# A change to a kernel

A Trainium2 kernel in Tile for eight cores. Each change is traced through the code before it is run; then its result is given, and at the end why.

## The inputs

From the reference program:

~~~python
D_MODEL = 1024
BATCH = 1
SEQ = 1024
DEPTH = 2
DEC_BATCH = 1
DEC_SEQ = 512
PAST_LEN = 128
GRID_W = 64
Q_BLOCK = 128
EPS = 1e-6
ROPE_THETA = 10000.0
NEG_INF = -1e30
A_HEADS = 8
A_HEAD_DIM = 64
DILATED_CONFIGS = ((128, 1), (512, 4), (2048, 16))
MLA_HEADS = 8
MLA_Q_RANK = 256
MLA_KV_RANK = 128
MLA_NOPE_DIM = 64
MLA_ROPE_DIM = 32
MLA_V_DIM = 64
C_HEADS = 16
C_KV_HEADS = 4
C_HEAD_DIM = 64
A_WIDTH = A_HEADS * A_HEAD_DIM
B_WIDTH = MLA_HEADS * MLA_V_DIM
AB_WIDTH = A_WIDTH + B_WIDTH
SPLIT_AB = list(np.cumsum([A_WIDTH, A_WIDTH, A_WIDTH, MLA_Q_RANK, MLA_KV_RANK, MLA_ROPE_DIM]))
IN_AB = 3 * A_WIDTH + MLA_Q_RANK + MLA_KV_RANK + MLA_ROPE_DIM + AB_WIDTH
C_WIDTH = C_HEADS * C_HEAD_DIM
C_KV_WIDTH = C_KV_HEADS * C_HEAD_DIM
SPLIT_C = list(np.cumsum([C_WIDTH, C_KV_WIDTH, C_KV_WIDTH]))
IN_C = C_WIDTH + 2 * C_KV_WIDTH + C_WIDTH
N_EVEN_LAYERS = (DEPTH + 1) // 2
N_ODD_LAYERS = DEPTH // 2
kernel_name = "hybrid_dilated_mla_axial_gqa_encoder"
def setup_float32(seed: int = 0) -> dict:
    key = jax.random.key(0)
    ks = jax.random.split(key, 16)
    def w(k, shape, fan_in):
        return jax.random.normal(k, shape, jnp.float32) * (fan_in ** -0.5)
    def gain(k, shape):
        return 1.0 + 0.05 * jax.random.normal(k, shape, jnp.float32)
    return {
        "x_prompt": jax.random.normal(ks[0], (BATCH, SEQ, D_MODEL), jnp.float32),
        "x_sample": jax.random.normal(ks[1], (DEC_BATCH, DEC_SEQ, D_MODEL), jnp.float32),
        "norm_pre": gain(ks[2], (DEPTH, D_MODEL)),
        "norm_post": gain(ks[3], (DEPTH, D_MODEL)),
        "w_in_ab": w(ks[4], (N_EVEN_LAYERS, D_MODEL, IN_AB), D_MODEL),
        "mla_q_norm": gain(ks[5], (N_EVEN_LAYERS, MLA_Q_RANK)),
        "w_uq": w(ks[6], (N_EVEN_LAYERS, MLA_Q_RANK, MLA_HEADS * (MLA_NOPE_DIM + MLA_ROPE_DIM)), MLA_Q_RANK),
        "mla_kv_norm": gain(ks[7], (N_EVEN_LAYERS, MLA_KV_RANK)),
        "w_ukv": w(ks[8], (N_EVEN_LAYERS, MLA_KV_RANK, MLA_HEADS * (MLA_NOPE_DIM + MLA_V_DIM)), MLA_KV_RANK),
        "w_out_ab": w(ks[9], (N_EVEN_LAYERS, AB_WIDTH, D_MODEL), AB_WIDTH),
        "w_in_c": w(ks[10], (N_ODD_LAYERS, D_MODEL, IN_C), D_MODEL),
        "c_q_norm": gain(ks[11], (N_ODD_LAYERS, C_HEAD_DIM)),
        "c_k_norm": gain(ks[12], (N_ODD_LAYERS, C_HEAD_DIM)),
        "w_out_c": w(ks[13], (N_ODD_LAYERS, C_WIDTH, D_MODEL), C_WIDTH),
    }
def setup_float32(seed=0):
    import zlib
    import numpy as np
    out = dict(_drawn_inputs(seed))
    spreads = {}
    factors = {'mla_q_norm': 3.33}
    for name, (base, spread) in spreads.items():
        noise = np.random.default_rng([zlib.crc32(name.encode()), seed]).standard_normal(out[name].shape)
        drawn = base * np.exp(spread * noise) if base else spread * noise
        out[name] = __import__('jax').numpy.asarray(drawn.astype(out[name].dtype))
    for name, factor in factors.items():
        out[name] = (out[name] * factor).astype(out[name].dtype)
    return out
def setup_inputs():
    return {k: jnp.asarray(v).astype(jnp.bfloat16) for k, v in setup_float32(0).items()}
~~~

## The kernel

This version passes the check below.

~~~python
import contextlib
import numpy as np
import concourse.bass as bass
import concourse.tile as tile
from concourse import mybir
F32, BF16, F16, I32 = mybir.dt.float32, mybir.dt.bfloat16, mybir.dt.float16, mybir.dt.int32
AF = mybir.ActivationFunctionType
ALU = mybir.AluOpType
AX = mybir.AxisListType
GROUPS = [list(range(8))]
EPS = 1e-6
SHARD = ("core_a", "core_b", "hbm")
TOK = ((0, 128), (128, 64))
WARM = 10
def input_shard_spec():
    return {
        "x_prompt": (None, SHARD, None),
        "x_sample": (None, SHARD, None),
    }
def _tables():
    fr = 10000.0 ** (-np.arange(16) / 16.0)
    rope = np.zeros((8, 128, 576), np.float32)
    dist = np.zeros((8, 128, 3, 1280), np.float16)
    p = np.arange(128)
    for c in range(8):
        for t, pos in enumerate((128 * c + p, 64 * c + p)):
            o = 192 * t
            ang = pos[:, None] * fr[None]
            cs, sn = np.cos(ang), np.sin(ang)
            rope[c, :, o + 0 : o + 32] = np.concatenate([cs, cs], 1)
            rope[c, :, o + 32 : o + 64] = np.concatenate([-sn, sn], 1)
            cc, ss = [], []
            for q in (pos // 64, pos % 64):
                a = q[:, None] * fr[None]
                cc += [np.cos(a), np.cos(a)]
                ss += [-np.sin(a), np.sin(a)]
            rope[c, :, o + 64 : o + 128] = np.concatenate(cc, 1)
            rope[c, :, o + 128 : o + 192] = np.concatenate(ss, 1)
        pos = np.concatenate([128 * c + p, 64 * c + p[:64]])
        ang = fr[:, None] * pos[None]
        cs, sn = np.cos(ang), np.sin(ang)
        rope[c, :, 384:576] = np.concatenate([np.ones((64, 192)), cs, cs, -sn, sn], 0)
        kp = 128 * np.arange(8)[None, :] + p[:, None]
        dp = kp[:, :, None] - (128 * c + np.arange(128))[None, None]
        ks = (64 * (p // 16) + p % 16)[:, None] + 16 * np.arange(4)[None]
        ds = ks[:, :, None] - (64 * c + np.arange(64))[None, None]
        d = np.abs(np.concatenate([dp.reshape(128, 1024), ds.reshape(128, 256)], 1))
        mult = (d <= 64).astype(int) + ((d % 4 == 0) & (d <= 256)) + (d % 16 == 0)
        dist[c, :, 0] = -d
        dist[c, :, 1] = mult
        dist[c, :, 2] = np.where(mult > 0, np.log(np.maximum(mult, 1)), -60000.0)
    return rope, dist
class Net:
    def __init__(self, tc, ins, outs, safe):
        self.tc, self.nc, self.ins, self.outs, self.safe = tc, tc.nc, ins, outs, safe
        self.n = 0
        self.par = 0
    def nm(self, s):
        self.n += 1
        return f"{'f' if self.safe else 'k'}{s}_{self.n}"
    def sb(self, shape, dt, tag, bufs=1):
        return self.pool.tile(shape, dt, name=self.nm(tag), tag=tag, bufs=bufs)
    def pb(self, shape=(128, 512), dt=F32):
        return self.psum.tile(list(shape), dt, name=self.nm("b"), tag="b", bufs=4)
    def ps(self):
        return self.psum.tile([128, 1024], F32, name=self.nm("s"), tag="s", bufs=2)
    def acopy(self, out, in_, scale=None):
        if scale is None:
            self.nc.scalar.copy(out, in_)
        else:
            self.nc.scalar.activation(out, in_, AF.Copy, scale=scale)
    def vcopy(self, out, in_, scale=None):
        if scale is None:
            self.nc.vector.tensor_copy(out, in_)
        else:
            self.nc.vector.tensor_scalar(out, in_, scale, None, op0=ALU.mult)
    def filler(self, n):
        z = self.ps()
        for i in range(2 * n):
            self.mm(z[:, 0:256], self.zlhs, self.zrhs)
    def mm(self, out, lhsT, rhs, start=True, stop=True):
        self.nc.tensor.matmul(out, lhsT=lhsT, rhs=rhs, start=start, stop=stop)
    def rstd(self, ms, n, eps=EPS):
        nc = self.nc
        rows = ms.shape[0]
        t = self.sb([rows, n], F32, f"rs_t{n}", 2)
        r = self.sb([rows, n], F32, f"rs_r{n}", 4)
        nc.vector.tensor_scalar(t[:], ms, eps, None, op0=ALU.add)
        nc.gpsimd.tensor_tensor(out=r[:], in0=t[:], in1=self.neghalf[:rows, :n], op=ALU.pow)
        return r
    def regroup(self, out, in_):
        self.nc.gpsimd.tensor_copy(
            out.rearrange("p j (r i) -> p j r i", r=8), in_.rearrange("p r (j i) -> p j r i", j=4)
        )
    @contextlib.contextmanager
    def exchange(self, outs, stream=None):
        with self.tc.collective(
            replica_groups=GROUPS, shared_outs=outs, sems=len(outs), stream=self.nm(stream) if stream else None
        ) as cc:
            i = iter(range(len(outs)))
            def send(out, in_, pattern="R p f -> S p R f"):
                k = next(i)
                inc = cc.remote_dma_broadcast_einops(out, in_, remote_sem=cc.sems[k], repeat=pattern)
                sent = cc.last_trigger
                cc.wait_inc(cc.sems[k], inc, acquire=[out])
                return sent
            yield send
    def after(self, dma, trigger):
        self.tc.add_manual_dep(
            dma.ins, trigger.ins.name,
            mybir.DependencyInfo(mybir.DependencyClass.Sync, mybir.DependencyReason.DATA), reason="send first",
        )
    def expo(self, S, groups, nk, nq, scale=1.0, bias=None):
        nc = self.nc
        P = self.sb([128, 1024], BF16, "P", 3 if self.safe else 4)
        if not self.safe:
            if bias is None:
                nc.scalar.activation(P[:], S[:], AF.Exp, scale=scale)
            else:
                h, o, w, zc = bias
                nc.scalar.activation(P[:], S[:], AF.Exp, scale=scale, accum_out=self.zraw[:, zc : zc + 1])
                pv = P[:].rearrange("p (g k) -> p g k", g=groups)
                nc.vector.tensor_tensor(out=pv, in0=pv, in1=self.E[:, h : h + groups, o : o + w], op=ALU.mult)
            return P
        sb = self.sb([128, 1024], F32, "safe_s", 1)
        nc.vector.tensor_scalar(sb[:], S[:], scale, None, op0=ALU.mult)
        if bias is not None:
            h, o, w, zc = bias
            for g in range(groups):
                b = self.sb([128, 1024], F32, "safe_b", 1)
                nc.vector.scalar_tensor_tensor(
                    b[:, :w], in0=self.dist[:, 0, o : o + w], scalar=float(2.0 ** -(h + g + 1)),
                    in1=self.dist[:, 2, o : o + w], op0=ALU.mult, op1=ALU.add,
                )
                v = sb[:, g * w : (g + 1) * w]
                nc.vector.tensor_tensor(out=v, in0=v, in1=b[:, :w], op=ALU.add)
        for g in range(groups):
            v = sb[:, g * nk * nq : (g + 1) * nk * nq].rearrange("p (k q) -> p k q", k=nk)
            mk = self.sb([128, nq], F32, "safe_mk", 1)
            nc.vector.tensor_reduce(mk[:], v.rearrange("p k q -> p q k"), axis=AX.X, op=ALU.max)
            mt = self.pb()
            nc.tensor.transpose(mt[:nq, :128], mk[:], self.ident32[:])
            m = self.sb([nq, 1], F32, "safe_m", 1)
            nc.vector.tensor_reduce(m[:], mt[:nq, :128], axis=AX.X, op=ALU.max)
            dg = self.sb([nq, nq], F32, "safe_dg", 1)
            nc.vector.tensor_scalar(dg[:], self.ident32[:nq, :nq], m[:, 0:1], None, op0=ALU.mult)
            mb = self.pb()
            nc.tensor.matmul(mb[:, :nq], lhsT=self.ones32[:nq, :], rhs=dg[:], start=True, stop=True)
            mbs = self.sb([128, nq], F32, "safe_mb", 1)
            nc.vector.tensor_copy(mbs[:], mb[:, :nq])
            nc.vector.tensor_tensor(
                out=v, in0=v, in1=mbs[:].unsqueeze(1).to_broadcast([128, nk, nq]), op=ALU.subtract
            )
        nc.scalar.activation(P[:], sb[:], AF.Exp)
        return P
    def normalize(self, o, z, out, zsave=None, gate=None):
        nc = self.nc
        rows, h = z.shape[0], z.shape[1]
        rz = self.sb([rows, h], F32, "rz", 4)
        nc.vector.reciprocal(rz[:], z)
        if gate is not None:
            nc.vector.tensor_scalar(rz[:], rz[:], gate[0], None, op0=ALU.mult)
        nc.vector.tensor_tensor(
            out=out, in0=o, in1=rz[:].unsqueeze(2).to_broadcast([rows, h, 64]), op=ALU.mult
        )
        if gate is not None:
            nc.vector.tensor_tensor(out=out, in0=out, in1=gate[1], op=ALU.mult)
        if zsave is not None:
            nc.vector.tensor_copy(zsave, z)
    def attend(self, units, hooks={}):
        wait = []
        for u, (score, ex, weighted) in enumerate(units):
            S = self.ps()
            score(S)
            P = self.expo(S, **ex)
            if u in hooks:
                hooks[u]()
            wait.append((weighted, P))
            if len(wait) > 2:
                f, p = wait.pop(0)
                f(p)
        for f, p in wait:
            f(p)
    def prompt_units(self, heads, kT, q, v, dst, scale, zs, bias=False, gate=None):
        st = {}
        def unit(i, h):
            def score(S):
                for R in range(8):
                    self.mm(S[:, R * 128 : R * 128 + 128], kT(h, R), q(h))
            def weighted(P):
                if i == 0:
                    st["o"] = self.pb((128, len(heads), 65))
                o = st["o"]
                for R in range(8):
                    self.mm(o[:, i, :], P[:, R * 128 : R * 128 + 128], v(h, R), R == 0, R == 7)
                if i == len(heads) - 1:
                    self.normalize(o[:, :, 0:64], o[:, :, 64], dst, zs, gate)
            ex = dict(groups=1, nk=8, nq=128, scale=scale, bias=(h, 0, 1024, h) if bias else None)
            return score, ex, weighted
        return [unit(i, h) for i, h in enumerate(heads)]
    def sample_unit(self, heads, kT, q, v, dst, scale, zs, bias=None, gate=None):
        def score(S):
            for i, h in enumerate(heads):
                for j in range(4):
                    self.mm(S[:, (i * 4 + j) * 64 : (i * 4 + j) * 64 + 64], kT(h, j), q(h))
        def weighted(P):
            o = self.pb((128, 4, 65))
            for i, h in enumerate(heads):
                for j in range(4):
                    self.mm(o[:64, i, :], P[:, (i * 4 + j) * 64 : (i * 4 + j) * 64 + 64], v(h, j), j == 0, j == 3)
            self.normalize(o[:64, :, 0:64], o[:64, :, 64], dst, zs, gate)
        ex = dict(groups=4, nk=4, nq=64, scale=scale, bias=bias and (heads[0], 1024, 256, bias))
        return score, ex, weighted
    def out_mm(self, yT, w, t, halves=(0, 1), wide=True, ks=range(8), ys=None, ends=(0, 7)):
        o, n = TOK[t]
        if ys is None:
            s = self.ps() if wide else None
            ys = [s[:, half * 512 : half * 512 + 512] if wide else self.pb()[:] for half in halves]
        for y, half in zip(ys, halves):
            for k in ks:
                self.mm(y[:n, :], yT[:, k, o : o + n], w[:, k, half * 512 : half * 512 + 512], k == ends[0], k == ends[1])
        return ys
    def out_norm(self, ys, gpost, xs, t, msx=None, wide=False):
        nc = self.nc
        n = TOK[t][1]
        ss = self.sb([n, 2], F32, f"oss{t}")
        tts = []
        def square(half):
            jk = self.sb([128, 512], BF16, "jk")
            nc.scalar.activation(
                jk[:n, :], ys[half][:n, :], AF.Square, scale=1024.0 ** -0.5, accum_out=ss[:, half : half + 1]
            )
        def gain(half):
            tt = self.sb([128, 512], BF16, "th", 2)
            nc.vector.tensor_tensor(
                out=tt[:n, :], in0=ys[half][:n, :], in1=gpost[:n, half * 512 : half * 512 + 512], op=ALU.mult
            )
            tts.append(tt)
        for f, half in ((square, 0), (square, 1), (gain, 0), (gain, 1)) if wide else ((square, 0), (gain, 0), (square, 1), (gain, 1)):
            f(half)
        ms = self.sb([n, 1], F32, f"oms{t}")
        nc.vector.scalar_tensor_tensor(ms[:], in0=ss[:, 0:1], scalar=EPS, in1=ss[:, 1:2], op0=ALU.add, op1=ALU.add)
        r = self.sb([n, 1], F32, f"orr{t}")
        nc.gpsimd.tensor_tensor(out=r[:], in0=ms[:], in1=self.neghalf[:n, 0:1], op=ALU.pow)
        def add():
            for half in range(2):
                cs = slice(half * 512, half * 512 + 512)
                nc.vector.scalar_tensor_tensor(
                    xs[t][:, cs], in0=tts[half][:n, :], scalar=r[:, 0:1], in1=xs[t][:, cs], op0=ALU.mult, op1=ALU.add
                )
        def squares():
            for half in range(2):
                jk = self.sb([128, 512], BF16, "jk")
                nc.scalar.activation(
                    jk[:n, :], xs[t][:, half * 512 : half * 512 + 512], AF.Square, scale=1024.0 ** -0.5,
                    accum_out=msx[:, half : half + 1],
                )
        return add, squares
    def run(self, tabs, flag_out=None):
        engines = {
            mybir.EngineType.PE, mybir.EngineType.Activation, mybir.EngineType.DVE, mybir.EngineType.Pool,
            mybir.EngineType.SP,
        }
        with self.tc.manual_schedule(engines=engines):
            self.body(tabs, flag_out)
    def body(self, tabs, flag_out):
        nc, tc, ins = self.nc, self.tc, self.ins
        rope_d, dist_d = tabs
        sb, mm = self.sb, self.mm
        wab, wc = ins["w_in_ab"][0], ins["w_in_c"][0]
        xs = [sb([128, 1024], BF16, "xp"), sb([64, 1024], BF16, "xs")]
        nc.sync.dma_start(out=xs[0][:], in_=ins["x_prompt"][0])
        nc.sync.dma_start(out=xs[1][:], in_=ins["x_sample"][0])
        def wslab(w, ap, c0, c1, after=None):
            d = nc.sync.dma_start(out=w, in_=ap.rearrange("(k p) c -> p k c", p=128)[:, :, c0:c1])
            if after is not None:
                self.after(d, after)
        def gload(eng, dst, src):
            eng.dma_start(out=dst, in_=src.rearrange("(k p) -> p k", p=128), allow_slow_non_contiguous=True)
        gcol = sb([128, 4, 8], BF16, "gcol")
        warm = sb([128, 1], F32, "warm")
        nc.vector.memset(warm[:], 0.0)
        nc.scalar.activation(warm[:], warm[:], AF.Exp)
        gload(nc.scalar, gcol[:, 0, :], ins["norm_pre"][0])
        w_lat = sb([128, 8, 416], BF16, "w8")
        wslab(w_lat[:], wab, 1536, 1952)
        wukv = sb([128, 8, 128], BF16, "wukv")
        nc.scalar.dma_start(out=wukv[:], in_=ins["w_ukv"][0].rearrange("p (h c) -> p h c", h=8))
        gload(nc.scalar, gcol[:, 2, 2:3], ins["mla_kv_norm"][0])
        gload(nc.scalar, gcol[:, 2, 0:2], ins["mla_q_norm"][0])
        pid = nc.sync.partition_id()
        rope = sb([128, 576], F32, "rope")
        nc.sync.dma_start(out=rope[:], in_=rope_d[bass.ds(pid, 1)].rearrange("c p f -> p (c f)"))
        self.dist = sb([128, 3, 1280], F16, "dist") if self.safe else sb([128, 2, 1280], F16, "gMk")
        nd = 3 if self.safe else 2
        nc.sync.dma_start(
            out=self.dist[:], in_=dist_d[bass.ds(pid, 1)].rearrange("c p t f -> p (c t) f")[:, 0:nd, :]
        )
        w_qkv = sb([128, 3, 8, 512], BF16, "w24")
        w_qa, w_ka, w_va = (w_qkv[:, i] for i in range(3))
        wslab(w_ka, wab, 512, 1024)
        wuq = sb([128, 2, 768], BF16, "wuq")
        nc.sync.dma_start(out=wuq[:], in_=ins["w_uq"][0].rearrange("(k p) c -> p k c", p=128))
        wslab(w_va, wab, 1024, 1536)
        self.neghalf = sb([128, 32], F32, "neghalf")
        nc.gpsimd.memset(self.neghalf[:], -0.5)
        self.ident32 = sb([128, 128], F32, "ident32" if self.safe else "latn0")
        nc.gpsimd.memset(self.ident32[:], 0.0)
        nc.gpsimd.affine_select(
            out=self.ident32[:], in_=self.ident32[:], compare_op=ALU.not_equal, fill=1.0, base=0,
            pattern=[[-1, 128]], channel_multiplier=1,
        )
        self.ident = ident = sb([128, 128], BF16, "ident")
        nc.gpsimd.tensor_copy(ident[:], self.ident32[:])
        krpad = sb([128, 2, 128], BF16, "krpad")
        nc.vector.memset(krpad[:], 0.0)
        qTp = sb([128, 8, 192], BF16, "qTp")
        nc.vector.memset(qTp[:], 0.0)
        self.ones = sb([128, 1], BF16, "ones")
        nc.vector.memset(self.ones[:], 1.0)
        if self.safe:
            self.ones32 = sb([128, 128], F32, "ones32")
            nc.vector.memset(self.ones32[:], 1.0)
        zall = sb([128, 2, 16], F32, "zall")
        nc.vector.memset(zall[:], 1.0)
        self.zraw = sb([128, 10], F32, "zraw")
        nc.vector.memset(self.zraw[:], 1.0)
        sendMk = sb([64, 8, 192], BF16, "sendM")
        sendMv = sb([128, 8, 65], BF16, "sendMv")
        sendR = sb([128, 192], BF16, "sendR")
        sendK = sb([128, 1288], BF16, "sendK")
        sendKv = sendK[:, 768:1288].rearrange("p (h c) -> p h c", h=8)
        sendVs = sb([64, 16, 65], BF16, "sendVs")
        for v in (sendMv[:], sendKv, sendVs[:]):
            nc.vector.memset(v[:, :, 64:65], 1.0)
        wgk = sb([128, 8, 128], BF16, "wgk")
        wg = sb([128, 8, 64], BF16, "wg")
        gM = sb([128, 16448], BF16, "gM")
        gMk = gM[:, 0:12288].rearrange("p (r h q) -> p r h q", r=8, h=8)
        gMv = gM[:, 12288:16448].rearrange("p (r h c) -> p r h c", r=8, h=8)
        gR = sb([128, 8, 192], BF16, "gR")
        gK = sb([128, 8, 1288], BF16, "gK")
        gVs = sb([128, 4, 1040], BF16, "gVs")
        zs = sb([128, 256], BF16, "junk")
        nc.gpsimd.memset(zs[:], 0.0)
        self.zlhs, self.zrhs = zs[:, 0:128], zs[:]
        self.filler(WARM)
        hT = sb([128, 8, 192], BF16, "hT")
        gc32 = sb([128, 4, 8], F32, "gc32")
        xn, rr = [], []
        for t, (o, n) in enumerate(TOK):
            ss = sb([n, 1], F32, f"hss{t}")
            h = sb([n, 1024], BF16, f"xn{t}")
            nc.scalar.activation(h[:], xs[t][:], AF.Square, scale=1024.0 ** -0.5, accum_out=ss[:])
            rr.append(self.rstd(ss[:], 1))
            xn.append(h)
        nc.gpsimd.memset(wgk[:, :, 64:128], 0.0)
        nc.scalar.copy(gc32[:, 2, 0:3], gcol[:, 2, 0:3])
        self.acopy(wgk[:, :, 0:64], wukv[:, :, 0:64], gc32[:, 2, 2:3])
        self.acopy(wg[:], wukv[:, :, 64:128], gc32[:, 2, 2:3])
        tps = []
        for t, (o, n) in enumerate(TOK):
            nc.vector.tensor_scalar(xn[t][:], xs[t][:], rr[t][:, 0:1], None, op0=ALU.mult)
            tp = self.pb((128, 8, 128), BF16)
            for k in range(8):
                nc.tensor.transpose(tp[:, k, :n], xn[t][:, k * 128 : (k + 1) * 128], ident[:n, :n])
            tps.append(tp)
        if not self.safe:
            self.E = sb([128, 8, 1280], BF16, "wE")
        def bias_exp(*hs):
            for h in hs:
                if not self.safe:
                    nc.scalar.activation(self.E[:, h, :], self.dist[:, 0, :], AF.Exp, scale=float(2.0 ** -(h + 1)))
        def bias_mult(*hs):
            for h in hs:
                if not self.safe:
                    nc.vector.tensor_tensor(out=self.E[:, h, :], in0=self.E[:, h, :], in1=self.dist[:, 1, :], op=ALU.mult)
        lps = []
        for t, (o, n) in enumerate(TOK):
            nc.vector.tensor_tensor(
                out=hT[:, :, o : o + n], in0=tps[t][:, :, :n], in1=gcol[:, 0, :].unsqueeze(2).to_broadcast([128, 8, n]),
                op=ALU.mult,
            )
            lp = self.pb()
            lps.append(lp)
            for k in range(8):
                mm(lp[:n, :416], hT[:, k, o : o + n], w_lat[:, k, 0:416], k == 0, k == 7)
        ckvT = sb([128, 192], BF16, "ckvT")
        cqT = sb([128, 2, 192], BF16, "cqT")
        def ka_pair(m, cp):
            kp = self.pb((128, 2, 192))
            for i in range(2):
                for k in range(8):
                    mm(kp[:, i, :], w_ka[:, k, (m + i) * 128 : (m + i + 1) * 128], hT[:, k, :], k == 0, k == 7)
            cp(sendK[:, m * 192 : (m + 2) * 192], kp[:].rearrange("p a b -> p (a b)"))
        rs = []
        for t, (o, n) in enumerate(TOK):
            lp = lps[t]
            ss = sb([n, 2], F32, f"lss{t}")
            jk = sb([128, 512], BF16, "jk")
            nc.scalar.activation(jk[:n, 0:128], lp[:n, 256:384], AF.Square, scale=128.0 ** -0.5, accum_out=ss[:, 1:2])
            nc.scalar.activation(jk[:n, 128:384], lp[:n, 0:256], AF.Square, scale=1.0 / 16.0, accum_out=ss[:, 0:1])
            rs.append(self.rstd(ss[:], 2))
            t1 = sb([n, 32], F32, f"kr1{t}")
            t2 = sb([n, 32], F32, f"kr2{t}")
            rp = rope[:n, 192 * t : 192 * t + 192]
            nc.vector.tensor_tensor(out=t1[:], in0=lp[:n, 384:416], in1=rp[:, 0:32], op=ALU.mult)
            nc.vector.tensor_tensor(out=t2[:, 0:16], in0=lp[:n, 400:416], in1=rp[:, 32:48], op=ALU.mult)
            nc.vector.tensor_tensor(out=t2[:, 16:32], in0=lp[:n, 384:400], in1=rp[:, 48:64], op=ALU.mult)
            nc.vector.tensor_tensor(
                out=krpad[:n, t, 64:128].rearrange("p (a b) -> p a b", a=2), in0=t1[:].unsqueeze(1).to_broadcast([n, 2, 32]),
                in1=t2[:].unsqueeze(1).to_broadcast([n, 2, 32]), op=ALU.add,
            )
        bias_exp(0)
        lns = []
        for t, (o, n) in enumerate(TOK):
            ln = sb([n, 384], BF16, f"latn{t}")
            nc.vector.tensor_scalar(ln[:, 256:384], lps[t][:n, 256:384], rs[t][:, 1:2], None, op0=ALU.mult)
            nc.scalar.activation(ln[:, 0:256], lps[t][:n, 0:256], AF.Copy, scale=rs[t][:, 0:1])
            lns.append(ln)
        wuqx = sb([128, 2, 8, 128], BF16, "wuqx")
        wuqh = wuq[:].rearrange("p k (h c) -> p k h c", h=8)
        def uq_columns(k):
            for d0, s0, n in ((0, 0, 96), (96, 80, 16), (112, 64, 16)):
                self.vcopy(wuqx[:, k, :, d0 : d0 + n], wuqh[:, k, :, s0 : s0 + n], gc32[:, 2, k : k + 1])
        uq_columns(0)
        ka_pair(0, self.acopy)
        for t, (o, n) in enumerate(TOK):
            ln = lns[t]
            tp = self.pb((128, 4, 128), BF16)
            nc.tensor.transpose(tp[:, 0, :n], ln[:, 256:384], ident[:n, :n])
            nc.tensor.transpose(tp[:, 1, :n], krpad[:n, t, :], ident[:n, :n])
            for k in range(2):
                nc.tensor.transpose(tp[:, 2 + k, :n], ln[:, k * 128 : (k + 1) * 128], ident[:n, :n])
            nc.vector.tensor_copy(ckvT[:, o : o + n], tp[:, 0, :n])
            nc.vector.tensor_copy(sendR[64:128, o : o + n], tp[64:128, 1, :n])
            nc.scalar.copy(cqT[:, :, o : o + n], tp[:, 2:4, :n])
        gMkf = gMk[0:64].rearrange("p r h q -> p r (h q)")
        gMvf = gMv.rearrange("p r h c -> p r (h c)")
        qmT = sb([128, 8, 192], BF16, "qmT")
        with self.exchange([gR[64:128], gMvf, gMkf, gK[:], gVs[:]]) as send:
            send(gR[64:128], sendR[64:128])
            for t, (o, n) in enumerate(TOK):
                vp = self.pb()
                mm(vp[:n, :], ckvT[:, o : o + n], wg[:].rearrange("p h c -> p (h c)"))
                dst = sendMv[:] if t == 0 else sendVs[:, 0:8]
                (self.acopy, self.vcopy)[t](dst[:, :, 0:64], vp[:n, :].rearrange("p (h c) -> p h c", h=8))
            sentV = send(gMvf, sendMv[:].rearrange("p h c -> p (h c)"))
            for m in range(0, 8, 2):
                kp = self.pb((128, 2, 192))
                for i in range(2):
                    mm(kp[:, i, :], wgk[:, m + i, :], ckvT[:])
                (self.acopy, self.vcopy)[m // 2 % 2](sendMk[:, m : m + 2, :], kp[0:64])
            sentK = send(gMkf, sendMk[:].rearrange("p h q -> p (h q)"))
            uq_columns(1)
            bias_exp(1, 2)
            for m in range(0, 8, 2):
                qp = self.pb((128, 2, 192))
                for i in range(2):
                    for k in range(2):
                        mm(qp[:, i, :], wuqx[:, k, m + i, :], cqT[:, k, :], k == 0, k == 1)
                nc.vector.tensor_tensor(
                    out=qmT[:, m : m + 2, :], in0=qp[:], in1=rope[:, 384:576].unsqueeze(1).to_broadcast([128, 2, 192]),
                    op=ALU.mult,
                )
            ka_pair(2, self.acopy)
            bias_exp(3, 4)
            for t, (o, n) in enumerate(TOK):
                vp = self.pb()
                for k in range(8):
                    mm(vp[:n, :], hT[:, k, o : o + n], w_va[:, k, :], k == 0, k == 7)
                dst = sendKv if t == 0 else sendVs[:, 8:16]
                self.acopy(dst[:, :, 0:64], vp[:n, :].rearrange("p (h c) -> p h c", h=8))
            send(gK[:], sendK[:])
            send(
                gVs[:], sendVs[:].rearrange("p h c -> p (h c)").rearrange_multi_partition("(j p) f -> j p f", j=4),
                "R j p f -> S (R p) j f",
            )
        bias_exp(5, 6, 7)
        for R in range(8):
            nc.vector.tensor_copy(gMk[64:128, R], gR[64:128, R, :].unsqueeze(1).to_broadcast([64, 8, 192]))
        bias_mult(*range(8))
        wslab(w_qa, wab, 0, 512, sentV)
        w_gate = sb([128, 8, 1024], BF16, "w24")
        wslab(w_gate[:], wab, 1952, 2976, sentK)
        w_o0 = sb([128, 8, 1024], BF16, "w16")
        wslab(w_o0[:], ins["w_out_ab"][0], 0, 1024)
        w_kv1 = sb([128, 8, 512], BF16, "w8")
        wslab(w_kv1[:], wc, 1024, 1536)
        gpost = []
        for l in range(2):
            gpost.append(sb([128, 1024], BF16, f"gpost{l}"))
            nc.sync.dma_start(out=gpost[l][:], in_=ins["norm_post"][l].partition_broadcast(128))
        gload(nc.sync, gcol[:, 1, :], ins["norm_pre"][1])
        gqk = sb([128, 2, 64], BF16, "gqk")
        nc.sync.dma_start(out=gqk[:, 0, :], in_=ins["c_q_norm"][0].partition_broadcast(128))
        nc.sync.dma_start(out=gqk[:, 1, :], in_=ins["c_k_norm"][0].partition_broadcast(128))
        gMs = sb([128, 8, 4, 128], BF16, "gMk")
        gKk = sb([128, 4, 4, 128], BF16, "wuqx")
        for a in range(8):
            self.regroup(gMs[:, a], gMk[:, :, a, 128:192])
        for a in range(4):
            self.regroup(gKk[:, a], gK[:, :, a * 192 + 128 : a * 192 + 192])
        O = [sb([128, 1024], BF16, "xn0"), sb([64, 1024], BF16, "xn1")]
        yT = sb([128, 8, 192], BF16, "sendM")
        gT = sb([128, 8, 192], BF16, "gT")
        mla_scale = 96.0 ** -0.5
        def Oh(t, c0):
            return O[t][:, c0 : c0 + 256].rearrange("p (h c) -> p h c", h=4)
        def qa_pair(m):
            qp = self.pb((128, 2, 192))
            for i in range(2):
                for k in range(8):
                    mm(qp[:, i, :], w_qa[:, k, (m + i) * 128 : (m + i + 1) * 128], hT[:, k, :], k == 0, k == 7)
            v = qTp[:].rearrange("p (m two) q -> p m two q", two=2)
            self.vcopy(v[0:64, m : m + 2, 0, :], qp[0:64], scale=0.125)
            self.vcopy(v[64:128, m : m + 2, 1, :], qp[64:128], scale=0.125)
        def gate_pair(c):
            g = self.pb((128, 2, 192))
            for i in range(2):
                for k in range(8):
                    mm(g[:, i, :], w_gate[:, k, (c + i) * 128 : (c + i + 1) * 128], hT[:, k, :], k == 0, k == 7)
            th = sb([128, 2, 192], F32, "th", 2)[:]
            nc.scalar.activation(th, g[:], AF.Tanh, scale=0.5)
            nc.vector.scalar_tensor_tensor(gT[:, c : c + 2, :], in0=th, scalar=1.0, in1=g[:], op0=ALU.add, op1=ALU.mult)
        heads = [list(range(4 * hg, 4 * hg + 4)) for hg in range(2)]
        units = []
        for hg in range(2):
            units += self.prompt_units(
                heads[hg], lambda h, R: gMk[:, R, h, 0:128], lambda h: qmT[:, h, 0:128],
                lambda h, R: gMv[:, R, h, :], Oh(0, 512 + hg * 256), mla_scale, zall[:, 0, 4 * hg : 4 * hg + 4],
            )
        for hg in range(2):
            units.append(self.sample_unit(
                heads[hg], lambda h, j: gMs[:, h, j, :], lambda h: qmT[:, h, 128:192],
                lambda h, j: gVs[:, j, h * 65 : h * 65 + 65], Oh(1, 512 + hg * 256), mla_scale,
                zall[:64, 1, 4 * hg : 4 * hg + 4],
            ))
        late = []
        for hg in range(2):
            late.append(self.sample_unit(
                heads[hg], lambda h, j: gKk[:, h // 2, j, :], lambda h: qTp[:, h, 128:192],
                lambda h, j: gVs[:, j, 520 + h * 65 : 585 + h * 65], Oh(1, hg * 256), 1.0,
                zall[:64, 1, 8 + 4 * hg : 12 + 4 * hg], bias=8 + hg,
            ))
        for hg in range(2):
            units += self.prompt_units(
                heads[hg], lambda h, R: gK[:, R, (h // 2) * 192 : (h // 2) * 192 + 128], lambda h: qTp[:, h, 0:128],
                lambda h, R: gK[:, R, 768 + h * 65 : 833 + h * 65], Oh(0, hg * 256), 1.0,
                zall[:, 0, 8 + 4 * hg : 12 + 4 * hg], bias=True,
            )
            if hg == 0:
                units += late
        def gated(t, kk):
            o, n = TOK[t]
            tp = self.pb((128, 4, 128), BF16)
            for k in range(4):
                nc.tensor.transpose(tp[:, k, :n], O[t][:, (kk + k) * 128 : (kk + k + 1) * 128], ident[:n, :n])
            nc.vector.scalar_tensor_tensor(
                yT[:, kk : kk + 4, o : o + n], in0=tp[:, :, :n], scalar=0.5, in1=gT[:, kk : kk + 4, o : o + n],
                op0=ALU.mult, op1=ALU.mult,
            )
        hooks = {
            4: lambda: qa_pair(0), 6: lambda: qa_pair(2), 17: lambda: gate_pair(4),
            18: lambda: (gate_pair(6), gated(0, 4), gated(1, 4)), 19: lambda: (gate_pair(0), gate_pair(2), gated(1, 0)),
        }
        self.attend(units, hooks)
        w_qg = sb([128, 2, 8, 1024], BF16, "gM")
        w_q1, w_gate1 = w_qg[:, 0], w_qg[:, 1]
        wslab(w_q1, wc, 0, 1024)
        wslab(w_gate1, wc, 1536, 2560)
        w_o1 = sb([128, 8, 1024], BF16, "w16" if self.safe else "wE")
        wslab(w_o1[:], ins["w_out_c"][0], 0, 1024)
        x1 = xs
        hT1 = sb([128, 8, 192], BF16, "hT")
        rx, rh = {}, {}
        def transposed(t):
            o, n = TOK[t]
            for kk in range(0, 8, 4):
                tp = self.pb((128, 4, 128), BF16)
                for k in range(4):
                    nc.tensor.transpose(tp[:, k, :n], x1[t][:, (kk + k) * 128 : (kk + k + 1) * 128], ident[:n, :n])
                nc.vector.tensor_tensor(
                    out=hT1[:, kk : kk + 4, o : o + n], in0=tp[:, :, :n],
                    in1=gcol[:, 1, kk : kk + 4].unsqueeze(2).to_broadcast([128, 4, n]), op=ALU.mult,
                )
        def row_scale(t, msx):
            n = TOK[t][1]
            m = sb([n, 1], F32, f"mx{t}")
            nc.vector.scalar_tensor_tensor(m[:], in0=msx[:, 0:1], scalar=EPS, in1=msx[:, 1:2], op0=ALU.add, op1=ALU.add)
            r = sb([n, 1], F32, f"rx{t}")
            nc.gpsimd.tensor_tensor(out=r[:], in0=m[:], in1=self.neghalf[:n, 0:1], op=ALU.pow)
            h = sb([n, 1], F32, f"rh{t}")
            nc.vector.tensor_scalar(h[:], r[:], 0.5, None, op0=ALU.mult)
            rx[t], rh[t] = r, h
        def qk_rope(x, n, H, t, w, out):
            W = H * 64
            self.par = 1 - self.par
            xv = sb([128, 512], F16, ("wuq", "gR")[self.par])
            nc.scalar.activation(xv[:n, :W], x, AF.Copy, scale=rx[t][:, 0:1])
            sq = sb([128, 512], F16, "wgk")
            ms = sb([128, 8], F32, "qms", 2)
            nc.scalar.activation(sq[:n, :W], xv[:n, :W], AF.Square, scale=0.125)
            t1 = sb([128, 512], F16, ("wg", "qt1")[self.par])
            t2 = sb([128, 512], F16, "sendMv")
            nc.vector.tensor_tensor(
                out=t1[:n, :W].rearrange("p (h d) -> p h d", h=H), in0=xv[:n, :W].rearrange("p (h d) -> p h d", h=H),
                in1=AB[:n, t, w, 0, :].unsqueeze(1).to_broadcast([n, H, 64]), op=ALU.mult,
            )
            nc.vector.tensor_reduce(ms[:n, :H], sq[:n, :W].rearrange("p (h d) -> p h d", h=H), axis=AX.X, op=ALU.add)
            r = self.rstd(ms[:n, :H], H)
            xr = xv[:n, :W].rearrange("p (h a b j) -> p h a b j", h=H, a=2, b=2)
            tv = t2[:n, :W].rearrange("p (h a b j) -> p h a b j", h=H, a=2, b=2)
            bv = AB[:n, t, w, 1, :].rearrange("p (a b j) -> p a b j", a=2, b=2)
            for b in range(2):
                nc.vector.tensor_tensor(
                    out=tv[:, :, :, b, :], in0=xr[:, :, :, 1 - b, :],
                    in1=bv[:, :, b, :].unsqueeze(1).to_broadcast([n, H, 2, 16]), op=ALU.mult,
                )
            nc.vector.tensor_tensor(out=t1[:n, :W], in0=t1[:n, :W], in1=t2[:n, :W], op=ALU.add)
            def scaled():
                if H == 4:
                    ov, iv = out.rearrange("p (h d) -> p h d", h=H), t1[:n, :W].rearrange("p (h d) -> p h d", h=H)
                    rv = r[:n, :H].unsqueeze(2).to_broadcast([n, H, 64])
                else:
                    ov = out.rearrange("p (i two d) -> p two i d", two=2, i=4)
                    iv = t1[:n, :].rearrange("p (two i d) -> p two i d", two=2, i=4)
                    rv = r[:n, :].rearrange("p (two i) -> p two i", two=2).unsqueeze(3).to_broadcast([n, 2, 4, 64])
                nc.vector.tensor_tensor(out=ov, in0=iv, in1=rv, op=ALU.mult)
            return scaled
        AB = sb([128, 2, 2, 2, 64], F16, "wukv")
        for t in range(2):
            for w in range(2):
                g = gqk[:, w, :]
                ro = rope[:, 192 * t : 192 * t + 192]
                nc.gpsimd.tensor_tensor(out=AB[:, t, w, 0, :], in0=ro[:, 64:128], in1=g, op=ALU.mult)
                gs = g.rearrange("p (a b j) -> p a b j", a=2, b=2)
                sv = ro[:, 128:192].rearrange("p (a b j) -> p a b j", a=2, b=2)
                dv = AB[:, t, w, 1, :].rearrange("p (a b j) -> p a b j", a=2, b=2)
                for b in range(2):
                    nc.gpsimd.tensor_tensor(out=dv[:, :, b, :], in0=sv[:, :, b, :], in1=gs[:, :, 1 - b, :], op=ALU.mult)
        send1 = sb([128, 648], BF16, "sendK")
        send1s = sb([64, 4, 65], BF16, "sendVs")
        nc.gpsimd.memset(send1[:, 256:520], 1.0)
        nc.gpsimd.memset(send1s[:], 1.0)
        kvs = {}
        def kv_mm(t):
            o, n = TOK[t]
            kp = self.pb()
            for k in range(8):
                mm(kp[:n, :], hT1[:, k, o : o + n], w_kv1[:, k, :], k == 0, k == 7)
            kvs[t] = kp
        def kv_post(t):
            o, n = TOK[t]
            kp = kvs[t]
            dst = send1[:, 256:516].rearrange("p (h c) -> p h c", h=4) if t == 0 else send1s[:]
            kk = sb([n, 256], BF16, f"latn{t}")
            fin = qk_rope(kp[:n, 0:256], n, 4, t, 1, kk[:])
            self.acopy(dst[:, :, 0:64], kp[:n, 256:512].rearrange("p (h c) -> p h c", h=4), rx[t][:, 0:1])
            return kk, fin
        def k_send(t, kk, cp):
            o, n = TOK[t]
            tp = self.pb((128, 2, 128), BF16)
            for m in range(2):
                nc.tensor.transpose(tp[:, m, :n], kk[:, m * 128 : m * 128 + 128], ident[:n, :n])
            c = (0, 520)[t]
            return lambda: cp(send1[:, c : c + 2 * n].rearrange("p (m q) -> p m q", m=2), tp[:, :, :n])
        g1all = sb([128, 5184], BF16, "gK")
        g1 = g1all[:, 0:4160].rearrange("p (r c) -> p r c", r=8)
        g1sk = g1all[:, 4160:5184].rearrange("p (r c) -> p r c", r=8)
        g1s = sb([128, 4, 260], BF16, "gVs")
        qT1 = sb([128, 2, 2, 4, 192], BF16, "gMk")
        nc.gpsimd.memset(qT1[:], 0.0)
        qq = [sb([128, 1024], BF16, "xn0"), sb([64, 1024], BF16, "xn1")]
        sg = [sb([128, 1024], BF16, "qmT"), sb([64, 1024], BF16, "qTp")]
        qps = {}
        def q_mm(half, t):
            o, n = TOK[t]
            qp = self.pb()
            for k in range(8):
                mm(qp[:n, :], hT1[:, k, o : o + n], w_q1[:, k, half * 512 : half * 512 + 512], k == 0, k == 7)
            qps[half, t] = qp
        def q_post(half, t):
            n = TOK[t][1]
            return qk_rope(qps[half, t][:n, :], n, 8, t, 0, qq[t][:, half * 512 : half * 512 + 512])
        def q_turn(half, t):
            o, n = TOK[t]
            tp = self.pb((128, 4, 128), BF16)
            qv = qq[t][:].rearrange("p (m i e) -> p m i e", m=2, i=4)
            for i in range(4):
                nc.tensor.transpose(tp[:, i, :n], qv[:, half, i, :], ident[:n, :n])
            self.acopy(qT1[0:64, half, 0, :, o : o + n], tp[0:64, :, :n])
            self.vcopy(qT1[64:128, half, 1, :, o : o + n], tp[64:128, :, :n])
        def gate1(t, half):
            o, n = TOK[t]
            cs = slice(half * 512, half * 512 + 512)
            g = self.pb()
            for k in range(8):
                mm(g[:n, :], hT1[:, k, o : o + n], w_gate1[:, k, cs], k == 0, k == 7)
            th = sb([128, 512], F32, "wuqx")
            nc.scalar.activation(th[:n, :], g[:n, :], AF.Tanh, scale=rh[t][:, 0:1])
            nc.vector.scalar_tensor_tensor(sg[t][:, cs], in0=th[:n, :], scalar=1.0, in1=g[:n, :], op0=ALU.add, op1=ALU.mult)
        msx = [sb([n, 2], F32, f"msx{t}") for t, (o, n) in enumerate(TOK)]
        ys = {}
        ys[0] = self.out_mm(yT, w_o0, 0, (0, 1), False, range(4, 8), None, (4, 3))
        def layer0_ok():
            a = sb([128, 32], F32, "oka")
            b = sb([128, 10], F32, "okb")
            mn = sb([128, 2], F32, "okm")
            zf = zall[:].rearrange("p a b -> p (a b)")
            nc.vector.tensor_scalar(a[:], zf, 1e-6, None, op0=ALU.is_ge)
            nc.vector.scalar_tensor_tensor(a[:], in0=zf, scalar=1e30, in1=a[:], op0=ALU.is_le, op1=ALU.mult)
            nc.vector.tensor_scalar(b[:], self.zraw[:], 1e24, None, op0=ALU.is_le)
            nc.vector.tensor_reduce(mn[:, 0:1], a[:], axis=AX.X, op=ALU.min)
            nc.vector.tensor_reduce(mn[:, 1:2], b[:], axis=AX.X, op=ALU.min)
            nc.vector.tensor_tensor(out=send1[:, 516:517], in0=mn[:, 0:1], in1=mn[:, 1:2], op=ALU.mult)
        layer0_ok()
        gated(0, 0)
        self.out_mm(yT, w_o0, 0, (0, 1), False, range(4), ys[0], (4, 3))
        add0, squares0 = self.out_norm(ys[0], gpost[0], xs, 0, msx[0])
        ys[1] = self.out_mm(yT, w_o0, 1)
        add0()
        squares0()
        transposed(0)
        row_scale(0, msx[0])
        add1, squares1 = self.out_norm(ys[1], gpost[0], xs, 1, msx[1], True)
        kv_mm(0)
        k0, fin0 = kv_post(0)
        q_mm(0, 0)
        fin0()
        kc = k_send(0, k0, self.acopy)
        add1()
        f00 = q_post(0, 0)
        kc()
        squares1()
        with self.exchange([g1]) as send:
            send(g1, send1[:, 0:520])
        gate1(0, 0)
        transposed(1)
        row_scale(1, msx[1])
        kv_mm(1)
        f00()
        q_turn(0, 0)
        k1, fin1 = kv_post(1)
        g1k = sb([128, 2, 4, 128], BF16, "gT")
        fq = {}
        def sample_k():
            k_send(1, k1, self.vcopy)()
            with self.exchange([g1sk, g1s[:]], "s") as send:
                send(g1sk, send1[:, 520:648])
                send(
                    g1s[:], send1s[:].rearrange("p h c -> p (h c)").rearrange_multi_partition("(j p) f -> j p f", j=4),
                    "R j p f -> S (R p) j f",
                )
        def q_norm(half, t):
            fq[half, t] = q_post(half, t)
        def g1k_regroup():
            for a in range(2):
                self.regroup(g1k[:, a], g1sk[:, :, a * 64 : a * 64 + 64])
        O1 = [sb([128, 1024], BF16, "rope"), sb([64, 1024], BF16, "xn1")]
        yT1 = sb([128, 8, 192], BF16, "sendM")
        gout = sb([128, 2, 8, 1024], BF16, "gM")
        gop, gos = gout[:, 0], gout[0:64, 1]
        def Og(x, t, g):
            return x[t][:, g * 256 : g * 256 + 256].rearrange("p (h c) -> p h c", h=4)
        def p_units(g):
            return self.prompt_units(
                list(range(4)), lambda i, R: g1[:, R, (g // 2) * 128 : (g // 2) * 128 + 128],
                lambda i: qT1[:, g // 2, g % 2, i, 0:128], lambda i, R: g1[:, R, 256 + g * 65 : 321 + g * 65],
                Og(O1, 0, g), 0.125, None, gate=(rh[0][:, 0:1], Og(sg, 0, g)),
            )
        def s_unit(g):
            return self.sample_unit(
                list(range(4)), lambda i, j: g1k[:, g // 2, j, :], lambda i: qT1[:, g // 2, g % 2, i, 128:192],
                lambda i, j: g1s[:, j, g * 65 : g * 65 + 65],
                Og(O1, 1, g), 0.125, None, gate=(rh[1][:, 0:1], Og(sg, 1, g)),
            )
        def turn(t, kk, n_k, cp):
            o, n = TOK[t]
            tp = self.pb((128, 4, 128), BF16)
            for k in range(n_k):
                nc.tensor.transpose(tp[:, k, :n], O1[t][:, (kk + k) * 128 : (kk + k + 1) * 128], ident[:n, :n])
            cp(yT1[:, kk : kk + n_k, o : o + n], tp[:, :n_k, :n])
        x2 = x1
        def sample_norm():
            fq["s"] = self.out_norm(ys[1], gpost[1], x2, 1)[0]
        def sample_out():
            fq["s"]()
            with self.exchange([gos], "e") as send:
                send(gos, x2[1][:])
            nc.sync.dma_start(out=self.outs[1][0].rearrange("(r p) d -> p r d", r=8), in_=gos)
        def sample_mm(half):
            ys[1] = (ys[1] if half else []) + self.out_mm(yT1, w_o1, 1, (half,), False)
        def prompt_mm(ks, first=False):
            ys[0] = self.out_mm(yT1, w_o1, 0, (0, 1), False, ks, None if first else ys[0])
        units = p_units(0) + p_units(1) + [s_unit(g) for g in range(4)] + p_units(2) + p_units(3)
        hooks = {
            0: lambda: (q_mm(0, 1), fin1()), 1: lambda: (sample_k(), q_norm(0, 1)), 2: lambda: q_mm(1, 1),
            3: lambda: (fq[0, 1](), q_norm(1, 1)), 4: lambda: (q_turn(0, 1), gate1(1, 0)),
            5: lambda: (fq[1, 1](), g1k_regroup()), 6: lambda: (q_turn(1, 1), q_mm(1, 0)), 7: lambda: q_norm(1, 0),
            8: lambda: gate1(1, 1), 9: lambda: fq[1, 0](), 10: lambda: q_turn(1, 0), 11: lambda: gate1(0, 1),
            12: lambda: turn(0, 0, 4, self.vcopy),
            13: lambda: turn(1, 0, 4, self.vcopy), 14: lambda: turn(1, 4, 4, self.vcopy),
            15: lambda: sample_mm(0), 16: lambda: sample_mm(1), 17: lambda: sample_norm(), 18: lambda: sample_out(),
            19: lambda: prompt_mm(range(4), True),
        }
        self.attend(units, hooks)
        turn(0, 4, 2, self.vcopy)
        prompt_mm(range(4, 6))
        turn(0, 6, 2, self.vcopy)
        if flag_out is not None:
            okc = sb([128, 1], BF16, "okc")
            nc.vector.tensor_reduce(okc[:], g1[:, :, 516], axis=AX.X, op=ALU.min)
            mx = sb([1, 2], F32, "mx")
            for w in range(2):
                nc.vector.tensor_reduce(mx[:, w : w + 1], gqk[0:1, w, :], axis=AX.X, op=ALU.max, apply_absolute_value=True)
            pr = sb([1, 1], F32, "pr")
            nc.vector.tensor_tensor(out=pr[:], in0=mx[:, 0:1], in1=mx[:, 1:2], op=ALU.mult)
            ok1 = sb([1, 1], F32, "ok1")
            nc.vector.tensor_scalar(ok1[:], pr[:], 8.0, 60.0, op0=ALU.mult, op1=ALU.is_le)
        prompt_mm(range(6, 8))
        self.out_norm(ys[0], gpost[1], x2, 0)[0]()
        with self.exchange([gop], "f") as send:
            send(gop, x2[0][:])
        nc.sync.dma_start(out=self.outs[0][0].rearrange("(r p) d -> p r d", r=8), in_=gop)
        if flag_out is not None:
            cnt = self.pb()
            mm(cnt[0:1, 0:1], okc[:], self.ones[:])
            ok2 = sb([1, 1], F32, "ok2")
            nc.vector.scalar_tensor_tensor(ok2[:], in0=cnt[0:1, 0:1], scalar=127.5, in1=ok1[:], op0=ALU.is_ge, op1=ALU.mult)
            nc.vector.tensor_scalar(flag_out, ok2[:], 0.5, None, op0=ALU.is_lt)
def kernel(tc, ins, outs):
    nc = tc.nc
    rope, dist = _tables()
    tabs = (nc.inline_tensor(rope, name="rope_tab"), nc.inline_tensor(dist, name="dist_tab"))
    with tc.sbuf_pool(name="flagp", bufs=1) as fp:
        flag = fp.tile([1, 1], I32, name="flag")
        net = Net(tc, ins, outs, False)
        with tc.sbuf_pool(name="sb", bufs=1) as net.pool, tc.psum_pool(name="ps", bufs=1) as net.psum:
            net.run(tabs, flag[:])
        rv = nc.values_load(flag[0:1, 0:1], min_val=0, max_val=1)
        with tc.If(rv != 0):
            net = Net(tc, ins, outs, True)
            with tc.sbuf_pool(name="sb2", bufs=1) as net.pool, tc.psum_pool(name="ps2", bufs=1) as net.psum:
                net.run(tabs)
~~~

## The check

Each version is built for the chip and then run in the instruction-level simulator with its race detector on. The run must end, and the outputs must be finite and agree with the reference within bounds. A version can fail by a data race, a semaphore race, a deadlock, NaN or inf, wrong values, a read of memory that it has not written, or a refusal by the build. The simulator fills memory that was never written with NaN and refuses most reads of bytes that still belong to an earlier tile. Tile gives a tile its slot at its first write; tiles of one tag take their slots in the order in which the code first writes them, while other ready work may be reordered; a deadlock over slots is found when the kernel is built.

## Change 1, to the kernel above

~~~diff
--- before.py
+++ after.py
@@ -3,6 +3,7 @@
 import concourse.bass as bass
 import concourse.tile as tile
 from concourse import mybir
+from concourse.libnrt import PhysicalAddress, get_dma_mask_from_physical, logical_to_physical_core_id
 F32, BF16, F16, I32 = mybir.dt.float32, mybir.dt.bfloat16, mybir.dt.float16, mybir.dt.int32
 AF = mybir.ActivationFunctionType
 ALU = mybir.AluOpType
@@ -105,6 +106,26 @@
                 cc.wait_inc(cc.sems[k], inc, acquire=[out])
                 return sent
             yield send
+    def gather(self, out, in_, stream):
+        def route(arm, rank):
+            at = arm.logical - arm.logical % 8
+            src, dst = (logical_to_physical_core_id(at + k, arm.node_id_4) for k in (rank, 0))
+            return PhysicalAddress.from_phys(dst, node_id=arm.node_id_4), get_dma_mask_from_physical(src, dst)
+        with self.tc.collective(
+            replica_groups=GROUPS, shared_outs=[out], sems=1, stream=self.nm(stream)
+        ) as cc:
+            for arm in self.tc.SwitchCoreId([mybir.EngineType.Pool]):
+                rank = arm.logical % 8
+                if rank == 0:
+                    cc.wait_entry_barrier(synchronizes=[out])
+                    total = sum(route(arm, k)[1].bit_count() for k in range(1, 8))
+                    cc.wait_inc(cc.sems[0], total, acquire=[out])
+                else:
+                    pa, mask = route(arm, rank)
+                    cc.remote_dma(
+                        out[:, rank - 1], in_, remote_sem=cc.sems[0], pid=pa.pnc, routing_id=pa.rid,
+                        dma_engine_mask=mask,
+                    )
     def after(self, dma, trigger):
         self.tc.add_manual_dep(
             dma.ins, trigger.ins.name,
@@ -760,7 +781,7 @@
         O1 = [sb([128, 1024], BF16, "rope"), sb([64, 1024], BF16, "xn1")]
         yT1 = sb([128, 8, 192], BF16, "sendM")
         gout = sb([128, 2, 8, 1024], BF16, "gM")
-        gop, gos = gout[:, 0], gout[0:64, 1]
+        gop, gos = gout[:, 0, 0:7], gout[0:64, 1, 0:7]
         def Og(x, t, g):
             return x[t][:, g * 256 : g * 256 + 256].rearrange("p (h c) -> p h c", h=4)
         def p_units(g):
@@ -786,9 +807,10 @@
             fq["s"] = self.out_norm(ys[1], gpost[1], x2, 1)[0]
         def sample_out():
             fq["s"]()
-            with self.exchange([gos], "e") as send:
-                send(gos, x2[1][:])
-            nc.sync.dma_start(out=self.outs[1][0].rearrange("(r p) d -> p r d", r=8), in_=gos)
+            self.gather(gos, x2[1][:], "e")
+            out = self.outs[1][0].rearrange("(r p) d -> p r d", r=8)
+            nc.sync.dma_start(out=out[:, 0], in_=x2[1][:])
+            nc.sync.dma_start(out=out[:, 1:8], in_=gos)
         def sample_mm(half):
             ys[1] = (ys[1] if half else []) + self.out_mm(yT1, w_o1, 1, (half,), False)
         def prompt_mm(ks, first=False):
@@ -820,9 +842,10 @@
             nc.vector.tensor_scalar(ok1[:], pr[:], 8.0, 60.0, op0=ALU.mult, op1=ALU.is_le)
         prompt_mm(range(6, 8))
         self.out_norm(ys[0], gpost[1], x2, 0)[0]()
-        with self.exchange([gop], "f") as send:
-            send(gop, x2[0][:])
-        nc.sync.dma_start(out=self.outs[0][0].rearrange("(r p) d -> p r d", r=8), in_=gop)
+        self.gather(gop, x2[0][:], "f")
+        out = self.outs[0][0].rearrange("(r p) d -> p r d", r=8)
+        nc.sync.dma_start(out=out[:, 0], in_=x2[0][:])
+        nc.sync.dma_start(out=out[:, 1:8], in_=gop)
         if flag_out is not None:
             cnt = self.pb()
             mm(cnt[0:1, 0:1], okc[:], self.ones[:])
~~~

### Trace

1. The diff, hunk by hunk.
- Import: three names from `concourse.libnrt`, used only by the new method.
- `gather`: a collective with one shared output, one semaphore and its own stream. A `SwitchCoreId` over Pool has a receiving arm for rank 0 and a sending arm for ranks 1 to 7.
- `gout` views: `gop` becomes `gout[:, 0, 0:7]`, [128, 7, 1024]; `gos` becomes `gout[0:64, 1, 0:7]`, [64, 7, 1024]. The tag stays `gM`, bufs 1.
- `sample_out`: exchange "e" becomes a gather. One store to `outs[1]` becomes two: row 0 from `x2[1]`, rows 1 to 7 from `gos`.
- Tail: the same for exchange "f", `gop`, `x2[0]` and `outs[0]`.

2. Shapes. The destination `out[:, rank - 1]` takes index 0 for rank 1, 3 for rank 4 and 6 for rank 7. Each slice is [64, 1024] for `gos` and [128, 1024] for `gop`, matching `x2[1]` and `x2[0]`. On the store side, `out[:, 1:8]` of the "p r d" view is [64, 7, 1024] or [128, 7, 1024], and `out[:, 0]` is [64, 1024] or [128, 1024]. Every index is in bounds, and rank k lands in output row k on core 0. All operands are BF16 in SBUF or DRAM, which a DMA can reach.

3. Does the new use of `gM` need more space? `gout` is still allocated as [128, 2, 8, 1024] BF16, which is 32768 bytes per partition, equal to `w_qg`. Only the views shrink, so there is no growth.

4. Semaphore count. Rank 0 waits for `total = sum(route(arm, k)[1].bit_count() for k in range(1, 8))`. Each sender uses `pa, mask = route(arm, rank)` and passes that same mask as `dma_engine_mask`. If sender k used four engines, its four would be inside the total. The Trainium skill's DMA page says each participating engine's last descriptor posts its strongly ordered +1 after that engine's data. A sum over seven masks, waited on in full, therefore covers all seven transfers; no smaller subset reaches it. How `remote_dma` turns a mask into increments is left out of the printed lines. Within them the two sides agree. One semaphore serves several transfers, but only the full total is waited on, so no partial total is mistaken for one sender's completion.

5. Can the arms block each other? On stream "e", rank 0's Pool enters `wait_entry_barrier(synchronizes=[out])` and then waits for the senders. Ranks 1 to 7 send `x2[1]`, which needs their own `fq["s"]()` and its `pow` on Pool, issued in `sample_norm` at hook 17, before the gather at hook 18. Nothing a sender does before "e" depends on rank 0's work after "e". Stream "f" follows in the same order on every core. No cycle appears in the printed lines.

6. May a sender land while core 0 still reads the old `gM`? The readers of `w_qg` are `q_mm`, last at hook 6, and `gate1`, last at hook 11. "e" is at hook 18. The collective names `out` in `shared_outs`, so the old tile's readers on core 0 are meant to be ordered before the ready signal. The sender's half of the barrier is inside `remote_dma` and is not printed; no fault can be read from it.

7. Local stores of row 0. `nc.sync.dma_start(out=out[:, 0], in_=x2[1][:])` reads `x2[1]` after `fq["s"]()`, whose two `scalar_tensor_tensor` calls write both halves. These are ordinary tile accesses and no later line rewrites `xs[1]`. The remote read of the same bytes is a read beside a read. The row-0 and rows-1-to-7 stores are disjoint in DRAM, so their order is immaterial.

8. Who writes `gos` on each core before `nc.sync.dma_start(out=out[:, 1:8], in_=gos)`? On core 0 the seven remote transfers fill indices 0 to 6 of partitions 0 to 63, and `acquire=[out]` orders the store behind them. On core 4, the taken arm is `else`. It writes `out[:, 3]`, but with `pid=pa.pnc` and `routing_id=pa.rid` built from `rank` to 0, so those bytes land on core 0. No arm on any core targets core 4: the destination index in `for k in (rank, 0)` is always 0. The same holds for cores 1 to 7.

9. Is the store skipped on those cores? The stores stand after `self.gather(...)`, outside the `SwitchCoreId`, whose engine list is Pool alone. The SP queue on core 4 therefore runs the read of `gos` like core 0. In the old code the broadcast pattern `"R p f -> S p R f"` filled all eight slots on each core, and each core waited; that fill is gone on seven cores.

10. What is in those bytes on core 4? `gout` takes the `gM` slot after `w_qg`. `gos` is `gout[0:64, 1]`, the same bytes as `w_gate1` on partitions 0 to 63. They were last written by `wslab(w_gate1, wc, 1536, 2560)`. No write under the name `gout` ever reaches them locally or remotely. The simulator refuses most reads of bytes that still belong to an earlier tile, and this store is such a read. It happens on every schedule and without the fallback branch.

11. Could something mark them as written on the senders? `shared_outs=[out]` announces the view to the collective on every core, and `acquire=[out]` appears only in the rank-0 arm. An announcement moves no bytes. Whether it transfers ownership of the slot on a non-receiving core is not printed, which leaves some doubt.

12. The tail repeats the pattern: `gop` on cores 1 to 7 is `w_q1`'s old memory, read by the store to `outs[0]`. It comes later than step 10. If the reads were tolerated, cores 1 to 7 would also hold their own rows at row 0 and weights in rows 1 to 7. Whether the comparison takes only core 0's outputs is not stated.

13. Weighing. Shapes, semaphore totals, progress between arms and space all close. The first fault met is the SP store of `gos` on cores 1 to 7, certain on every schedule, reading bytes last written as `w_gate1`. Wrong values on the other cores rank second, since the read precedes any comparison. A pass would need the stale read to be accepted and only core 0's output to be judged. The forecast is a refused read of another tile's data.

Verdict before the run: it reads memory that it has not written, or goes out of bounds (chance of passing: 36 in 100).

### Result

The version read memory that it had not written, or went out of bounds.

~~~text
concourse.bass_interp.WorkerFailure: Worker process crashed during simulation: 2 (exit code 1), 3 (exit code 1), 4 (exit code 1), 6 (exit code 1), 7 (exit code 1), 8 (exit code 1)
Worker 2 raised RuntimeError: Attempt to read data for sbuf tensor kgM_246_1380 (id: 180) accessed memory that's potentially conflicting with
- kgM_162_1111 (line 63, id: 110)
(The other workers' errors are in this exception's `ra
~~~

## Trying a fix

Step 10 found it, step 12 its twin: kgM_246_1380 is `gout`, kgM_162_1111 is `w_qg`, and worker 2's message breaks off after `ra`. Only core 0 receives, so the patch lets only core 0 store rows 1 to 7, at both printed places; filling the other cores by the old broadcast would undo the gather.

~~~diff
--- before.py
+++ after.py
@@ -811,5 +811,7 @@
             out = self.outs[1][0].rearrange("(r p) d -> p r d", r=8)
             nc.sync.dma_start(out=out[:, 0], in_=x2[1][:])
-            nc.sync.dma_start(out=out[:, 1:8], in_=gos)
+            for arm in tc.SwitchCoreId([mybir.EngineType.SP]):
+                if arm.logical % 8 == 0:
+                    nc.sync.dma_start(out=out[:, 1:8], in_=gos)
         def sample_mm(half):
             ys[1] = (ys[1] if half else []) + self.out_mm(yT1, w_o1, 1, (half,), False)
@@ -846,5 +848,7 @@
         out = self.outs[0][0].rearrange("(r p) d -> p r d", r=8)
         nc.sync.dma_start(out=out[:, 0], in_=x2[0][:])
-        nc.sync.dma_start(out=out[:, 1:8], in_=gop)
+        for arm in tc.SwitchCoreId([mybir.EngineType.SP]):
+            if arm.logical % 8 == 0:
+                nc.sync.dma_start(out=out[:, 1:8], in_=gop)
         if flag_out is not None:
             cnt = self.pb()
~~~

The seven sending cores no longer read `gout`, and core 0's two stores still wait for the counts acquired on `gos` and `gop`. The space total is unchanged. The risks are a switch on SP whose arms are empty for ranks 1 to 7, the increments each mask really yields, and a comparison that takes other cores' outputs. The first fault may have hidden any of these, but a pass is somewhat more likely than not. Chance of passing: 66 in 100.

The patched version passed the check.

The run confirms that the stale reads were the fault; it was not run on a chip. The patch cures it: senders skip both stores, core 0 keeps its own, and the gather stays. It gives up rows 1 to 7 of `outs` on cores 1 to 7, while row 0 there still takes each core's own rows. The `gop` hunk was not tested alone.

## Why change 1 failed

The rule, from the check's text and the message: most reads of bytes that still belong to an earlier tile are refused, this store's read among them. A tile that reuses a slot has to be written on each core that reads it, and a remote write gives it bytes on its destination core alone. In the kernel before the change the broadcast filled all eight slots on every core.

By the code, a chip would have stored old weights there, while rank 0's slots are filled by the seven transfers.

The trace in hindsight. The forecast was right, by the right cause; steps 8 to 10 decided it. Step 5 is false in "then waits for the senders": `cc.wait_inc` by default executes nothing and holds no engine; later accesses of `out` wait. After the switch that wait is for the largest count of the arms, and the join pads a sender's count up to it, so in the failing version a sender's store was let through although no data had landed there. Step 10 is false in "`gos` is `gout[0:64, 1]`, the same bytes as `w_gate1`": it is `gout[0:64, 1, 0:7]`, 7 of 8 slabs, 7168 of 8192 columns. The result settles step 11: announcing `shared_outs` gives no ownership on a sender. In the patched version cores 1 to 7 no longer write rows 1 to 7 and still put their own rows at row 0, so the comparison evidently does not judge their outputs, which step 12 left open. Steps 4 and 6 rested on unprinted `remote_dma` internals.

To carry over. When a broadcast to all cores becomes a gather to one, check each later read of the destination that still runs on every core: on cores that only send, either the read must go or some line must write the reused slot first.
